# A change to a kernel

A Trainium2 kernel in raw Bass. Each change is traced through the code before it is run; then its result is given, and at the end why.

## The inputs

From the reference program:

~~~python
D_MODEL = 2048
BATCH = 1
SEQ = 256
DEPTH = 1
ATT_HEADS = 16
ATT_KV_HEADS = 2
HEAD_DIM = 64
ATT_WIDTH = ATT_HEADS * HEAD_DIM
KV_WIDTH = ATT_KV_HEADS * HEAD_DIM
GROUP = ATT_HEADS // ATT_KV_HEADS
WINDOW = 128
BLOCK = 128
ROT_DIM = HEAD_DIM // 4
ROPE_THETA = 500000.0
HG_HEADS = 8
HG_EXPAND = 128
HG_HEAD_V = 128
HG_F_WIDTH = HG_HEADS * HG_EXPAND
HG_V_WIDTH = HG_HEADS * HG_HEAD_V
CHUNK = 64
N_LB = DEPTH + 1
FFN_HIDDEN = ((8 * D_MODEL // 3 + 255) // 256) * 256
N_MOD = 6
IN_COLS = ATT_WIDTH + 2 * KV_WIDTH + 2 * HG_F_WIDTH + 2 * HG_V_WIDTH + 2 * D_MODEL
EPS = 1e-6
PLE_DIM = 256
ATT_HEAD_DIM = 64
ATT_WIDTH_2 = D_MODEL // 2
ATT_HEADS_2 = ATT_WIDTH_2 // ATT_HEAD_DIM
BAND_CHUNKS = 9
MAX_REL_DIST = 256
GLA_HEADS = 4
GLA_WIDTH = D_MODEL // 2
GLA_DV = GLA_WIDTH // GLA_HEADS
GLA_KEY_WIDTH = GLA_WIDTH // 2
GLA_DK = GLA_KEY_WIDTH // GLA_HEADS
GLA_GATE_RANK = 16
GLA_GATE_TAU = 16.0
MIX_WIDTH = ATT_WIDTH_2 + GLA_WIDTH
D_FF = 5632
CONV_WIDTH = 3
def setup_inputs(seed=0):
    out = dict(first_inputs(seed))
    for name, value in second_inputs(seed + 1).items():
        if name != "x":
            out[name + "_2"] = value
    return out
def setup_inputs(seed=0):
    import zlib
    import numpy as np
    out = dict(_drawn_inputs(seed))
    spreads = {}
    factors = {'attn_sinks': 2.68,
     'hg_lower_bounds': 3.502,
     'gla_norm_w_2': 3.563,
     'b_ffn_conv_2': 4.668,
     'norm_ple_w_2': 27.221,
     'att_rel_bias_2': 3.854}
    for name, (base, spread) in spreads.items():
        noise = np.random.default_rng([zlib.crc32(name.encode()), seed]).standard_normal(out[name].shape)
        drawn = base * np.exp(spread * noise) if base else spread * noise
        out[name] = __import__('jax').numpy.asarray(drawn.astype(out[name].dtype))
    for name, factor in factors.items():
        out[name] = (out[name] * factor).astype(out[name].dtype)
    return out
~~~

## The kernel

This version passes the check below. Parts that the changes do not touch are left out, as marked.

~~~python
from contextlib import ExitStack, contextmanager
import numpy as np
import concourse.bass as bass
from concourse import mybir
from concourse.alu_op_type import AluOpType as ALU
ACT = mybir.ActivationFunctionType
AX_X = mybir.AxisListType.X
F32 = mybir.dt.float32
F32R = mybir.dt.float32r
I32 = mybir.dt.int32
P = 128
TOK = 256
TT = TOK // P
D = 2048
KD = D // P
COLS = 512
KU = 4
EPS = 1e-6
ATT_H, KV_H, HD = 16, 2, 64
ATT_W, KV_W = ATT_H * HD, KV_H * HD
HG_H, HG_D = 8, 128
HG_W = HG_H * HG_D
CHUNK = 64
# ... lines 24 to 37 left out
RANK = 16
TAU = 16.0
PLE = 256
# ... lines 41 to 48 left out
LEVELS = [32, 16, 8, 4, 2, 1]
INV_FREQ = np.float32(ROPE_THETA) ** (-np.arange(0, 2 * ROT_HALF, 2, dtype=np.float32)
                                      / np.float32(2 * ROT_HALF))
ROUNDER = 12582912.0
TURN_PARTS = [6.28125, int((2 * np.pi - 6.28125) * 2 ** 21) / 2 ** 21]
TURN_PARTS.append(float(np.float32(2 * np.pi - sum(TURN_PARTS))))
FFN_PARTS = [(0, 6), (6, 5)]
class Phase:
    def __init__(self, plan, iters, groups, mod=None, quarters=False, pair0=0):
        self.iters, self.groups = iters, groups
        self.halves, self.units, self.end, self.items = [], [], [], []
        mod = mod or [0] * len(groups)
        self.mod_units = weight_units = 0
        self.split_at = []
# ... lines 63 to 76 left out
        if quarters:
# ... lines 78 to 81 left out
            groups = []
        head = next((g for g, x in enumerate(groups) if x is not None), 0)
        for g, group in enumerate(groups):
# ... lines 85 to 97 left out
            self.end.append(len(self.halves))
        self.mod_base = plan.mod_units
        plan.mod_units += iters * self.mod_units
        self.sums = [next(g for g in range(len(groups)) if sum(mod[:g + 1]) >= 4 * (n + 1))
                     for n in range(self.mod_units // 4)]
        self.buffers = 1 if iters > 1 and len(self.sums) == 1 else 2
        self.turn = -(-len(self.units) // 4) * 4
        self.n0 = plan.n
        plan.n += iters * self.turn
        self.split_turn = -(-weight_units // 2) * 4
        self.split0 = plan.split
        plan.split += iters * self.split_turn
        self.fill0, per = list(plan.fill), [0] * 4
        self.occ = []
        for j in range(len(self.units)):
            self.occ.append(per[j % 4])
            per[j % 4] += 1
        self.per = per
        plan.fill = [a + iters * b for a, b in zip(plan.fill, per)]
        self.q0, self.qper = list(plan.q), [0, 0]
        self.pair, self.use = [], []
        for g, group in enumerate(self.groups):
            p = (g + pair0) % 2
            self.pair.append(p)
            self.use.append(self.qper[p])
            if group is not None and not (quarters and g > 1):
                self.qper[p] += 1
        plan.q = [a + iters * b for a, b in zip(plan.q, self.qper)]
    def half(self, i, idx):
        if idx >= len(self.halves):
            i, idx = i + 1, idx - len(self.halves)
        g, j, h, _ = self.halves[idx]
        at = self.split_at[j] + h
        after = self.split_turn
        if idx + 1 < len(self.halves):
            after = self.split_at[self.halves[idx + 1][1]] + self.halves[idx + 1][2]
        full = 16 * (self.fill0[j % 4] + i * self.per[j % 4] + self.occ[j] + 1)
        return (self.split0 + i * self.split_turn + at, at % 4, after - at,
                2 * (self.n0 + i * self.turn + j) + h, j % 4, h, full, self.units[j][3])
    def vector_items(self, i, idx):
        if idx >= len(self.halves):
            i, idx = i + 1, idx - len(self.halves)
        at = next(n for n, x in enumerate(self.items) if x[1:] == ("half", idx))
        found = []
# ... lines 142 to 153 left out
    def unit_number(self, i, j):
        return self.n0 + i * self.turn + j
    def done(self, i, g):
        g_, j, h, _ = self.halves[self.end[g] - 1]
        return 4 + self.split0 + i * self.split_turn + self.split_at[j] + h + 1
    def free(self, i, g):
        p = self.pair[g]
        return 1 + self.q0[p] + i * self.qper[p] + self.use[g]
    def freed(self, i, g):
        return self.free(i, g) + 1
class Plan:
    def __init__(self):
        self.n, self.split, self.fill, self.q, self.mod_units = 0, 0, [0] * 4, [0, 0], 0
        full = (KD, COLS)
        half = (ATT_W // P, COLS)
        self.first = Phase(self, 1, [full, full, (KD, 2 * KV_W), full], quarters=True)
        self.mix_in = Phase(self, 1, [None] * 4 + [full] * 7
                            + [full, half] * (2 * D // COLS) + [full] * (D // COLS),
                            mod=[0] * 4 + [2, 2, 2, 1, 1, 2, 2] + [0] * 4 + [2, 1] * 3
                            + [3, 1] * 3 + [4, 4, 4, 3])
        self.up1, self.down1 = [], []
        for _, n in FFN_PARTS:
            self.up1.append(Phase(self, n, [full, full]))
            self.down1.append(Phase(self, 2, [(4 * n, COLS), (4 * n, COLS)], mod=[0, 4]))
# ... lines 178 to 189 stand in the diff
    (5, 0): [("rope", ALL_BANKS)],
    (5, 1): [("rope4", (1, 0, 0, 0))],
# ... lines 192 to 240 left out
SIDE_2 = {
# ... lines 242 to 251 left out
    (9, 1): [("attn1_t3", ALL_BANKS)],
    (9, 2): [("gate", (1, 1, 0, 0))],
# ... lines 254 to 259 stand in the diff
    (15, 1): [("heads1", ALL_BANKS)],
}
# ... lines 262 to 267 left out
def bank_uses(plan):
    uses = [("cols", (1, 0, 0, 0)), ("conv", (1, 1, 1, 1)), ("bias", (1, 0, 0, 0)), ("norm0", (2, 2, 2, 2)),
            ("ada", (4, 0, 0, 0)), ("first_kv", (0, 1, 0, 0)), ("first_qh", (0, 0, 1, 1))]
    for at in sorted(SIDE):
        uses += SIDE[at]
    uses += [
        ("norm1", (2, 2, 2, 2)), ("mod_down0", (0, 0, 0, 2)), ("mod_down1", (0, 0, 0, 2)),
        ("norm2", (2, 2, 2, 2))]
# ... lines 276 to 282 stand in the diff
    at, full, base, full_base = [0] * 4, [0] * 4, {}, {}
    for name, uses in bank_uses(plan):
        base[name], full_base[name] = tuple(at), tuple(full)
        at = [a + u for a, u in zip(at, uses)]
        if name not in UNCOUNTED:
            full = [a + u for a, u in zip(full, uses)]
# ... lines 289 to 296 left out
def build_program(nc, a, out):
    plan = Plan()
    bank0, bank_full0 = bank_bases(plan)
    with ExitStack() as ctx:
# ... lines 301 to 303 left out
        def sem(name):
            if name not in sems:
                sems[name] = ctx.enter_context(nc.semaphore(name))
            return sems[name]
        X0 = -(-nc.sbuf_base // 32) * 32
        x = sb("x", [P, TT, D])
        tokbuf = sb("tokbuf", [P, TT, D])
        h_hi = sb("h_hi", [P, KD, TOK], F32R)
        h_lo = sb("h_lo", [P, KD, TOK], F32R)
        raw = sb("raw", [P, 4, KU, COLS])
        w_hi = sb("w_hi", [P, 4, 2, COLS], F32R)
        w_lo = sb("w_lo", [P, 4, 2, COLS], F32R)
# ... lines 316 to 347 left out
        def place(name, kb, shape, dt=F32):
            size = 4
            for n in shape[1:]:
                size *= n
            assert kb * 1024 + size <= ARENA_KB * 1024, name
            return nc.alloc_sbuf_tensor_at(name, shape, dt, offset=ARENA0 + int(kb * 1024))
# ... lines 354 to 419 left out
        p_tok = place("p_tok", 60, [P, TT, PLE])
# ... lines 421 to 427 stand in the diff
        part_sq4 = place("part_sq4", 59, [P, TT, D // COLS])
        out_row = place("out_row", 48, [P, D])
# ... lines 430 to 435 stand in the diff
        split_hi, split_lo, w_used = sem("split_hi"), sem("split_lo"), sem("w_used")
        psum_free = [sem("psum_free0"), sem("psum_free1")]
        bank_full = [sem(f"bank_full{n}") for n in range(4)]
# ... lines 439 to 445 left out
        class Chain:
            def __init__(self, eng, name):
                self.eng, self.sem, self.n = eng, sem(name), 0
# ... lines 449 to 454 left out
        def filled(name, b, k=0):
            return bank_full0[name][b] + k + 1
# ... lines 457 to 466 left out
        def mod_bias_uses(ph, i, n):
            first, per = [0, 0], [0, 0]
# ... lines 469 to 537 left out
        def mod_pe(pe, ph, i, g, only=None):
            for n, due in enumerate(ph.sums):
# ... lines 540 to 543 left out
                stage, k = mod_bank(ph, i, n)
# ... lines 545 to 547 left out
                sum_pe(pe, mod_acc[place_][:, b, :], o, not 12 <= MOD_COLUMNS[mod_of(ph)][n] < 20
                       ).then_inc(bank_full[3], 1)
                pe.wait_ge(bank_full[3], filled(stage, 3, k))
                pe.sem_inc(sem("mod_summed"), 1)
        def mod_dve(dve, ph, i, g, only=None):
            for n, due in enumerate(ph.sums):
                if (due != g) if only is None else n != only:
                    continue
                stage, k = mod_bank(ph, i, n)
                dve.wait_ge(bank_full[3], filled(stage, 3, k))
# ... lines 558 to 564 left out
        def load_phase(sp, ph, source):
            with turns(sp, ph.iters) as i:
                for j, (g, k0, nk, ncol) in enumerate(ph.units):
                    if g == "mod":
                        load_mod(sp, ph, i, j, k0)
                        continue
                    sp.wait_ge(split_lo, 2 * ph.unit_number(i, j) + 2)
                    if ph.iters > 1:
                        sp.sem_inc(sem("slot_seen"), 1)
                    sp.dma_start(raw[:, j % 4, 0:nk, 0:ncol], source(i, g, k0, nk, ncol)
                                 ).then_inc(raw_full[j % 4], 16)
        def split_w_hi(act, ph, i, first, last):
            for idx in range(first, last):
                m, slot, inc, _, rs, h, full, ncol = ph.half(i, idx)
                act.wait_ge(raw_full[rs], full)
                act.wait_ge(w_used, m + 1)
                nc.scalar.activation(w_hi[:, slot, :, 0:ncol], raw[:, rs, 2 * h:2 * h + 2, 0:ncol],
                                     ACT.Copy).then_inc(split_hi, inc)
        def split_w_lo(dve, ph, i, first, last):
            for idx in range(first, last):
                m, slot, _, _, rs, h, full, ncol = ph.half(i, idx)
                for kind, turn, n, number, inc in ph.vector_items(i, idx):
                    if kind == "mod":
                        add_mod(dve, ph, turn, n, number, inc)
                        continue
                    dve.wait_ge(split_hi, m + 1)
                    nc.vector.tensor_tensor(w_lo[:, slot, :, 0:ncol],
                                            raw[:, rs, 2 * h:2 * h + 2, 0:ncol],
                                            w_hi[:, slot, :, 0:ncol].bitcast(F32),
                                            ALU.subtract).then_inc(split_lo, inc)
        def span(ph, g, final=False, part=None):
            first = (ph.end[g - 1] if g else 0) + 4
            last = ph.end[g] + 4
            if part is not None:
                first, last = first + part[0], first + part[1]
            if final:
                first, last = min(first, len(ph.halves)), min(last, len(ph.halves))
            return first, last
        def products(pe, ph, i, g, hi, lo, k_first=0, transposed=False, ready=None,
# ... lines 604 to 609 left out
            for idx in range(start + part[0], start + part[1]):
                _, slot, inc, m, _, _, _, ncol = ph.half(i, idx)
# ... lines 612 to 728 left out
        def first_h_act(act, q):
            act.wait_ge(sem("first_scaled"), q + 1)
            nc.scalar.activation(h_hi[:, 4 * q:4 * q + 4, :], tmp[:].rearrange("p a b t -> p (a b) t"),
                                 ACT.Copy).then_inc(sem("first_hi"), 1)
# ... lines 733 to 738 stand in the diff
        def transpose_pair_pe(pe, stage, src, b, r=None, first=0):
            pe.wait_ge(bank_free[b % 4], fill(stage, b % 4, b // 4))
            for k in range(2):
                for t in range(TT):
                    o = bank[:, b % 4, (2 * k + t) * P:(2 * k + t + 1) * P]
                    tile = src[:, t, (first + 2 * b + k) * P:(first + 2 * b + k + 1) * P]
                    if r is None:
                        mm = pe.transpose(o, tile, ident[:])
                    else:
                        mm = pe.matmul(o, tile, diag[:, t, :], start=(k == 0 and t == 0),
                                       stop=(k == 1 and t == 1), skip_group_check=True)
            mm.then_inc(bank_full[b % 4], 1)
        def normed_products(pe, ph, stage, r, transposed=False):
            for b in range(4):
                transpose_pair_pe(pe, stage, x, b, r)
            for h in range(KD // 2):
# ... lines 755 to 763 stand in the diff
                    nc.scalar.activation(hi[:, 2 * b:2 * b + 2, :], tmp[:, b % 2, :, :], ACT.Copy
                                         ).then_inc(sem(f"{stage}_hi"), 1)
                    continue
                act.wait_ge(bank_full[b % 4], filled(stage, b % 4, b // 4))
                if gain is None:
                    nc.scalar.activation(hi[:, 2 * b:2 * b + 2, :],
                                         bank[:, b % 4, :].rearrange("p (k t) -> p k t", k=2),
                                         ACT.Copy).then_inc(sem(f"{stage}_hi"), 1)
                    continue
                for k in range(2):
                    f = 2 * b + k
                    nc.scalar.activation(hi[:, f, :], bank[:, b % 4, k * TOK:(k + 1) * TOK],
                                         ACT.Identity, scale=gain[:, f:f + 1]
# ... lines 777 to 783 stand in the diff
                                        hi[:, 2 * b:2 * b + 2, :].bitcast(F32), ALU.subtract
                                        ).then_inc(bank_free[b % 4], 1)
            if shift is not None:
                for b in range(tiles // 2):
                    dve.wait_ge(bank_full[b % 4], filled(stage, b % 4, b // 4))
                    if b >= 2:
                        dve.wait_ge(bank_free[(b - 2) % 4], emptied(stage, (b - 2) % 4, (b - 2) // 4))
                    for k in range(2):
                        f = 2 * b + k
                        ins = nc.vector.tensor_scalar(
                            tmp[:, b % 2, k, :], bank[:, b % 4, k * TOK:(k + 1) * TOK],
                            gain[:, f:f + 1], shift[:, f:f + 1], ALU.mult, ALU.add)
                    ins.then_inc(sem(f"{stage}_scaled"), 1)
                    if b:
                        lower(b - 1)
                    if between and b > 4:
                        split_w_lo(dve, between, 0, b - 1, b)
                lower(tiles // 2 - 1)
                if between:
# ... lines 803 to 809 stand in the diff
                    nc.vector.tensor_tensor(lo[:, 2 * b:2 * b + 2, :],
                                            bank[:, b % 4, :].rearrange("p (k t) -> p k t", k=2),
                                            hi[:, 2 * b:2 * b + 2, :].bitcast(F32), ALU.subtract
                                            ).then_inc(bank_free[b % 4], 1)
                    continue
                dve.wait_ge(sem(f"{stage}_hi"), 2 * b + 2)
                for k in range(2):
                    f = 2 * b + k
                    ins = nc.vector.scalar_tensor_tensor(
                        lo[:, f, :], bank[:, b % 4, k * TOK:(k + 1) * TOK], gain[:, f:f + 1],
                        hi[:, f, :].bitcast(F32), ALU.mult, ALU.subtract)
                ins.then_inc(bank_free[b % 4], 1)
            if between:
                split_w_lo(dve, between, 0, 7, 8)
        def tile_ready(pe, stage, b):
            if isinstance(stage, list):
                stage, b = stage[b]
            pe.wait_ge(bank_free[b % 4], emptied(stage, b % 4, b // 4))
# ... lines 828 to 962 left out
        REC = [(HG_H, HG_D, qs, key, kend_t, scores, vh, state, fac[0]),
# ... lines 964 to 1088 left out
        W_pg, W_pp = weights("w_ple_gate_2"), weights("w_ple_proj_2")
        def cut(w, k0, nk, c0, ncol):
            return w[:, k0:k0 + nk, bass.ds(c0, ncol)]
# ... lines 1092 to 1096 left out
        at = 0
# ... lines 1098 to 1104 left out
        def gain_of(name):
            return cols[:, ROW[name]:ROW[name] + KD]
# ... lines 1107 to 1122 left out
        def _(sp):
# ... lines 1124 to 1158 left out
            for part, (g0, n) in enumerate(FFN_PARTS):
                load_phase(sp, plan.up1[part], lambda i, g, k0, nk, ncol: cut(
                    W_fi, k0, nk, (i + g0) * COLS + g * FFN, ncol))
                if part == 0:
                    sp.wait_ge(sem("x_ready"), 8)
# ... lines 1164 to 1167 left out
            def mix_in2_source(i, g, k0, nk, ncol):
                if g > 12:
                    return cut(W_out2, k0, nk, (g - 13) * COLS, ncol)
                c0 = [0, COLS, A2, A2 + COLS, 2 * A2, 2 * A2 + COLS, QG0, KG0, LR0, RG0, RG0 + COLS,
# ... lines 1172 to 1189 stand in the diff
                for n in range(2):
                    sp.wait_ge(sem(("result0", "result1", "result2")[t + t * n]), 1 if t else n + 1)
                    half = slice(n * D // 2, (n + 1) * D // 2)
                    sp.dma_start(o[:, t, half], tokbuf[:, t, half]).then_inc(sem("stored"), 16)
            sp.wait_ge(sem("stored"), 16 * 2 * TT)
        @block.scalar
        def _(act):
# ... lines 1197 to 1202 left out
            for b in range(KD // 2):
                act.wait_ge(bank_full[b % 4], filled("norm0", b % 4, b // 4))
# ... lines 1205 to 1365 left out
            for g in range(len(ph.groups)):
                for s, part in enumerate(parts(ph, g)):
# ... lines 1368 to 1383 left out
                    if g <= 12 and s == 2:
                        act.wait_ge(w_used, ph.done(0, g))
                        ps, free = psum[ph.pair[g]], psum_free[ph.pair[g]]
                        flat = ps[:].rearrange("p b (f t) -> p (b f) t", t=TOK)
                        if g < 2:
                            nc.scalar.activation(q2_t[:, 4 * g:4 * g + 4, :], flat, ACT.Copy,
                                                 scale=HD ** -0.5).then_inc(free, 1)
                        elif g < 4:
                            nc.scalar.activation(k2_t[:, 4 * (g - 2):4 * (g - 1), :], flat, ACT.Copy
                                                 ).then_inc(free, 1)
                        elif g < 6:
                            nc.scalar.activation(va[:, :, (g - 4) * COLS:(g - 3) * COLS], ps[:], ACT.Copy
                                                 ).then_inc(free, 1)
                        elif g == 6:
                            nc.scalar.activation(qg[:], flat, ACT.Copy).then_inc(free, 1)
                        elif g == 7:
                            nc.scalar.activation(kg[:], flat, ACT.Copy).then_inc(free, 1)
                        elif g == 8:
                            nc.scalar.activation(lr_tok[:], ps[:, :, 0:RANK], ACT.Copy).then_inc(free, 1)
                        elif g < 11:
                            nc.scalar.activation(
                                tokbuf[:, :, D // 2 + (g - 9) * COLS:D // 2 + (g - 8) * COLS],
                                ps[:], ACT.Silu).then_inc(free, 1)
                        else:
# ... lines 1408 to 1413 stand in the diff
                                             ).then_inc(bank_free[1], 1)
# ... lines 1415 to 1422 left out
                    if at == (14, 0):
# ... lines 1424 to 1429 stand in the diff
                    split_w_hi(act, ph, i, *span(ph, g))
                    act.wait_ge(psum_free[ph.pair[g]], ph.freed(i, g))
                    for t in range(TT):
                        nc.scalar.activation(junk[:, t * COLS:(t + 1) * COLS],
                                             x[:, t, bass.ds(i * 2 * COLS + g * COLS, COLS)],
# ... lines 1435 to 1443 stand in the diff
                    for g in range(2):
                        split_w_hi(act, ph, i, *span(ph, g, part=(begun, 8) if g == 0 else None))
                        act.wait_ge(w_used, ph.done(i, g))
# ... lines 1447 to 1458 left out
                if part == 0:
# ... lines 1460 to 1467 stand in the diff
                        split_w_hi(act, ph, i, *span(ph, g))
                        if part == 1:
                            act.wait_ge(psum_free[g], ph.freed(i, g))
                            for t in range(TT):
                                nc.scalar.activation(junk[:, t * COLS:(t + 1) * COLS],
                                                     x[:, t, bass.ds(i * 2 * COLS + g * COLS, COLS)],
# ... lines 1474 to 1491 stand in the diff
                if g:
# ... lines 1493 to 1498 left out
            for g in range(len(ph.groups)):
# ... lines 1500 to 1502 left out
                act.wait_ge(w_used, ph.done(0, g))
                if g > 1:
                    act.wait_ge(sem("ple_added"), g - 1)
                nc.scalar.activation(sig_p[:, g % 2], psum[g % 2][:], ACT.Sigmoid).then_inc(psum_free[g % 2], 1)
# ... lines 1507 to 1527 left out
        def _(dve):
# ... lines 1529 to 1774 left out
            for g in range(len(ph.groups)):
                for s, part in enumerate(parts(ph, g)):
# ... lines 1777 to 1787 left out
                    if at == (9, 2):
# ... lines 1789 to 1797 left out
                        for b in range(2):
                            dve.wait_ge(bank_free[b], emptied("gate", b))
# ... lines 1800 to 1802 left out
                    if at == (10, 1):
# ... lines 1804 to 1813 left out
                        chunks = lg[:].rearrange("p h (c e) -> p (h c) e", e=CHUNK)
                        nc.vector.tensor_tensor(
# ... lines 1816 to 1821 stand in the diff
                            "p h (c e) -> p h c e", e=CHUNK)[:, :, :, CHUNK - 1]).then_inc(sem("gla_fac"), 1)
                        nc.vector.scalar_tensor_tensor(qg[:], qg[:], GLA_DK ** -0.5, ebuf[0][:], ALU.mult, ALU.mult
# ... lines 1824 to 1843 left out
            with turns(dve, ph.iters) as i:
                for g in range(2):
                    split_w_lo(dve, ph, i, *span(ph, g, part=(0, 3)))
                    dve.wait_ge(w_used, ph.done(i, g))
                    xs = x[:, :, bass.ds(i * 2 * COLS + g * COLS, COLS)]
# ... lines 1849 to 1857 stand in the diff
                    for g in range(2):
                        split_w_lo(dve, ph, i, *span(ph, g, part=(begun, 8) if g == 0 else None))
# ... lines 1860 to 1871 left out
                        ins.then_inc(psum_free[g], 1)
                if part == 0:
# ... lines 1874 to 1881 stand in the diff
                        split_w_lo(dve, ph, i, *span(ph, g))
# ... lines 1883 to 1900 stand in the diff
                dve.wait_ge(sem("ple_added"), g + 1)
                nc.vector.tensor_tensor(tokbuf[:, :, part], xs,
                                        out_row[:, part].unsqueeze(1).to_broadcast([P, TT, COLS]), ALU.mult
                                        ).then_inc(sem("out_gained"), 1)
            split_w_lo(dve, ph, 0, *span(ph, last, True))
            part = slice(last * COLS, D)
# ... lines 1907 to 1913 stand in the diff
                nc.vector.tensor_tensor(tokbuf[:, t, part], xs, out_row[:, part], ALU.mult
# ... lines 1915 to 1920 left out
                for n in range(t, 2):
                    half = tokbuf[:, t, n * D // 2:(n + 1) * D // 2]
# ... lines 1923 to 1925 left out
        def _(pool):
            chain = Chain(pool, "pool_order")
            pool.sem_inc(sem("hid_lo"), 1)
            pool.sem_inc(sem("hid2_lo"), 1)
            pool.sem_inc(sem("hid_ready"), 1)
# ... lines 1931 to 2063 left out
        def _(pe):
# ... lines 2065 to 2191 left out
            for g in range(1, len(ph.groups)):
                for s, part in enumerate(parts(ph, g)):
# ... lines 2194 to 2210 left out
                    if at == (9, 0):
                        pe.wait_ge(psum_free[ph.pair[8]], ph.freed(0, 8))
                        pe.wait_ge(bank_free[1], fill("low_rank", 1))
                        for t in range(TT):
                            mm = pe.matmul(bank[0:RANK, 1, t * P:(t + 1) * P], lr_tok[:, t, :], ident[:],
                                           start=(t == 0), stop=(t == 1), skip_group_check=True)
                        mm.then_inc(bank_full[1], 1)
                    if at == (9, 2):
                        pe.wait_ge(bank_free[1], emptied("low_rank", 1))
                        pe.wait_ge(sem("w_up_g_full"), 16)
                        for f in range(GLA_H):
                            if f % 2 == 0:
                                pe.wait_ge(bank_free[f // 2], fill("gate", f // 2))
                            mm = pe.matmul(bank[:, f // 2, (f % 2) * TOK:(f % 2 + 1) * TOK],
                                           w_up_g[:, f * P:(f + 1) * P], gate_lr[:], start=(f % 2 == 0),
                                           stop=(f % 2 == 1), skip_group_check=True)
                            if f % 2:
                                mm.then_inc(bank_full[f // 2], 1)
                    if at == (10, 1):
                        pe.wait_ge(bank_free[0], emptied("attn1_v3", 0))
                        transpose_pe(pe, "att1", tokbuf, A2 // P)
                    if at == (11, 2):
# ... lines 2233 to 2238 stand in the diff
                        recurrence_updates_pe(pe, 1, (0, 1))
                    if at == (13, 1):
# ... lines 2241 to 2243 left out
                    if at == (15, 1):
                        pe.wait_ge(sem("heads1_ready"), 1)
                        transpose_pe(pe, "heads1", tokbuf, GLA_W // P, first=A2 // P)
            ph = plan.mix_out2
            with turns(pe, ph.iters) as i:
# ... lines 2249 to 2254 stand in the diff
                ph = plan.up2[part]
                if part == 0:
                    products(pe, ph, 0, 1, h_hi, h_lo, transposed=True)
# ... lines 2258 to 2287 stand in the diff
            for g in range(1, last):
                products(pe, ph, 0, g, h_hi, h_lo)
            products(pe, ph, 0, last, h_hi, h_lo, part=(0, 4))
            for t in range(TT):
                o = psum[ph.pair[last]][:, t, :]
                used = 0
                for idx in range(ph.end[last] - 4, ph.end[last]):
                    _, slot, inc, m, *_ = ph.half(0, idx)
                    used += inc
                    if t == 0:
                        pe.wait_ge(split_lo, 8 + m + 1)
                    for kk in range(2):
                        k = ph.halves[idx][3] + kk
                        wh, wl = w_hi[:, slot, kk, :], w_lo[:, slot, kk, :]
                        xh, xl = h_hi[:, k, t * P:(t + 1) * P], h_lo[:, k, t * P:(t + 1) * P]
                        pe.matmul(o, xh, wh, start=False, stop=False, skip_group_check=True)
                        pe.matmul(o, xh, wl, start=False, stop=False, skip_group_check=True)
                        mm = pe.matmul(o, xl, wh, start=False, stop=k == KD - 1, skip_group_check=True)
                if t == 0:
                    mm.then_inc(sem("ple_tile"), 1)
                else:
                    mm.then_inc(w_used, used)
# ... lines 2310 to 2331 left out
~~~

## The check

Each version is built for the chip and then run in the instruction-level simulator with its race detector on. The run must end, and the outputs must be finite and agree with the reference within bounds. A version can fail by a data race, a semaphore race, a deadlock, NaN or inf, wrong values, a read of memory that it has not written, or a refusal by the build. The simulator fills memory that was never written with NaN and refuses most reads of bytes that still belong to an earlier tile.

## Change 1, to the kernel above

~~~diff
--- before.py
+++ after.py
@@ -178,12 +178,12 @@
         self.mix_in2 = Phase(self, 1, [full] * 8 + [(KD, RANK)] + [full] * 4
                              + [half] * (D // COLS))
         self.mix_out2 = Phase(self, D // COLS // 2, [half, half], pair0=1)
+        self.proj = [Phase(self, 1, [(2 * PLE // P, COLS // 2)] * 2, pair0=1)]
         self.up2, self.down2 = [], []
         for _, n in FFN_PARTS:
             self.up2.append(Phase(self, n, [full, full]))
             self.down2.append(Phase(self, 2, [(4 * n, COLS), (4 * n, COLS)]))
-        self.proj = Phase(self, 1, [(2 * PLE // P, COLS)] * 2)
-        self.q = [n + 1 for n in self.q]
+        self.proj.append(Phase(self, 1, [(2 * PLE // P, COLS // 2)] * 2))
         self.ple = Phase(self, 1, [full] * (D // COLS))
 ALL_BANKS = (1, 1, 1, 1)
 SIDE = {
@@ -254,6 +254,7 @@
     (10, 0): [("attn1_v3", (1, 0, 0, 0))],
     (10, 1): [("att1", ALL_BANKS)],
     (11, 2): [("gla", (1, 1, 0, 0)), ("rec1_k", (0, 0, 1, 1))],
+    (12, 1): [("ple", (1, 0, 0, 0))],
     (13, 0): [("rec1_u0", (1, 1, 0, 0)), ("rec1_u1", (0, 0, 1, 1))],
     (13, 1): [("rec1_u2", (1, 1, 0, 0))],
     (14, 0): [("rec1_o", ALL_BANKS)],
@@ -276,7 +277,7 @@
     for at in sorted(SIDE_2):
         uses += SIDE_2[at]
     return uses + [
-        ("norm3", (2, 2, 2, 2)), ("ple", (1, 0, 0, 0)),
+        ("norm3", (2, 2, 2, 2)),
         ("norm4", (2, 2, 2, 2))]
 UNCOUNTED = ("first_kv", "first_qh")
 def bank_bases(plan):
@@ -421,7 +422,6 @@
         p_hi = place("p_hi", 62, [P, PLE // P, TOK], F32R)
         p_lo = place("p_lo", 64, [P, PLE // P, TOK], F32R)
         junk_p = place("junk_p", 0, [P, D])
-        proj = place("proj", 8, [P, 4, TT, COLS])
         sig_p = place("sig_p", 24, [P, 2, TT, COLS])
         out_sq = place("out_sq", 32, [P, TT, D // COLS])
         part_sq = place("part_sq", 49, [P, 2, TT, D // COLS])
@@ -430,6 +430,7 @@
         psum = [ctx.enter_context(nc.psum_tensor(f"psum{n}", [P, 2, COLS], F32)) for n in range(2)]
         bank = ctx.enter_context(nc.psum_tensor("bank", [P, 4, COLS], F32))
         whole = tmp[:].rearrange("p t b c -> p t (b c)")
+        proj = [tokbuf[:, :, c * COLS:(c + 1) * COLS] for c in range(4)]
         merged_att = [tokbuf[:, :, 0:COLS], tokbuf[:, :, COLS:2 * COLS], merged_2[:],
                       tmp[:].rearrange("p t b c -> p t (b c)")]
         raw_full = [sem(f"raw_full{n}") for n in range(4)]
@@ -733,6 +734,23 @@
         def first_unit(q, g):
             at = 2 * (len(plan.first.groups) * q + g)
             return at, at + 2
+        def proj_products(pe, n):
+            ph = plan.proj[n]
+            for idx in range(len(ph.halves)):
+                j, c = idx // 2, idx % 2
+                _, slot, inc, m, *_ = ph.half(0, idx)
+                pe.wait_ge(split_lo, 8 + m + 1)
+                if c == 0:
+                    pe.wait_ge(psum_free[ph.pair[j]], ph.free(0, j))
+                for k in range(2):
+                    wh, wl = w_hi[:, slot, k, 0:COLS // 2], w_lo[:, slot, k, 0:COLS // 2]
+                    for t in range(TT):
+                        o = psum[ph.pair[j]][:, t, c * COLS // 2:(c + 1) * COLS // 2]
+                        xh, xl = p_hi[:, k, t * P:(t + 1) * P], p_lo[:, k, t * P:(t + 1) * P]
+                        pe.matmul(o, xh, wh, start=k == 0 and c == 0, stop=False, skip_group_check=True)
+                        pe.matmul(o, xh, wl, start=False, stop=False, skip_group_check=True)
+                        mm = pe.matmul(o, xl, wh, start=False, stop=k == 1 and c == 1, skip_group_check=True)
+                mm.then_inc(w_used, inc)
         def transpose_pe(pe, stage, src, tiles, r=None, first=0):
             for b in range(tiles // 2):
                 transpose_pair_pe(pe, stage, src, b, r, first)
@@ -755,9 +773,9 @@
                 products(pe, ph, 0, 0, h_hi, h_lo, transposed=transposed, ready=stage, part=(h, h + 1))
                 if h < 4:
                     transpose_pair_pe(pe, stage, x, 4 + h, r)
-        def split_act(act, stage, hi, tiles, gain=None, shift=None, between=None):
+        def split_act(act, stage, hi, tiles, gain=None, shift=None, between=None, ahead=4):
             for b in range(tiles // 2):
-                if between and b > 4:
+                if between and b > ahead:
                     split_w_hi(act, between, 0, b - 1, b)
                 if shift is not None:
                     act.wait_ge(sem(f"{stage}_scaled"), b + 1)
@@ -777,7 +795,7 @@
                                          ).then_inc(sem(f"{stage}_hi"), 1)
             if between:
                 split_w_hi(act, between, 0, 7, 8)
-        def split_dve(dve, stage, hi, lo, tiles, gain=None, shift=None, between=None):
+        def split_dve(dve, stage, hi, lo, tiles, gain=None, shift=None, between=None, ahead=4):
             def lower(b):
                 dve.wait_ge(sem(f"{stage}_hi"), b + 1)
                 nc.vector.tensor_tensor(lo[:, 2 * b:2 * b + 2, :], tmp[:, b % 2, :, :],
@@ -803,7 +821,7 @@
                     split_w_lo(dve, between, 0, 7, 8)
                 return
             for b in range(tiles // 2):
-                if between and b > 4:
+                if between and b > ahead:
                     split_w_lo(dve, between, 0, b - 1, b)
                 if gain is None:
                     dve.wait_ge(sem(f"{stage}_hi"), b + 1)
@@ -1172,18 +1190,25 @@
                       VG0, VG0 + COLS][g]
                 return cut(W_in2, k0, nk, c0, ncol)
             load_phase(sp, plan.mix_in2, mix_in2_source)
+            def load_proj(n):
+                ph = plan.proj[n]
+                for j in range(2):
+                    sp.wait_ge(split_lo, 2 * ph.unit_number(0, j) + 2)
+                    for c in range(2):
+                        sp.dma_start(raw[:, j % 4, 2 * c:2 * c + 2, 0:COLS // 2],
+                                     cut(W_pp, 0, 2, (2 * n + j) * COLS + c * COLS // 2, COLS // 2)
+                                     ).then_inc(raw_full[j % 4] if c else sem("proj_piece"), 16)
+                        if c == 0:
+                            sp.wait_ge(sem("proj_piece"), 16 * (2 * n + j + 1))
             load_phase(sp, plan.mix_out2, lambda i, g, k0, nk, ncol: cut(
                 W_out2, k0 + A2 // P, nk, i * 2 * COLS + g * COLS, ncol))
+            load_proj(0)
             for part, (g0, n) in enumerate(FFN_PARTS):
                 load_phase(sp, plan.up2[part], lambda i, g, k0, nk, ncol: cut(
                     W_fu2, k0, nk, (i + g0) * COLS + g * FFN, ncol))
                 load_phase(sp, plan.down2[part], lambda i, g, k0, nk, ncol: cut(
                     W_fd2, 4 * g0 + k0, nk, i * 2 * COLS + g * COLS, ncol))
-            ph = plan.proj
-            for j in range(2):
-                sp.wait_ge(split_lo, 2 * ph.unit_number(0, j) + 2)
-                sp.dma_start(raw[:, j % 4].rearrange("p (k a) c -> p k (a c)", a=2),
-                             cut(W_pp, 0, 2, 2 * j * COLS, 2 * COLS)).then_inc(raw_full[j % 4], 16)
+            load_proj(1)
             load_phase(sp, plan.ple, lambda i, g, k0, nk, ncol: cut(W_pg, k0, nk, g * COLS, ncol))
             o = out.rearrange("b (t p) d -> p (b t) d", p=P)
             for t in range(TT):
@@ -1408,6 +1433,12 @@
                             act.wait_ge(bank_full[3], filled("attn1_s3", 3))
                             nc.scalar.activation(vg[:, :, (g - 11) * COLS:(g - 10) * COLS], ps[:], ACT.Copy
                                                  ).then_inc(free, 1)
+                    if at == (12, 0):
+                        act.wait_ge(bank_full[1], filled("gate", 1))
+                        act.dma_start(p_tok[:], a["p_2"].rearrange("l b (t p) c -> p (l b t) c", p=P)
+                                      ).then_inc(sem("p_full"), 16)
+                    if at == (12, 1):
+                        split_act(act, "ple", p_hi, 2)
                     if at == (9, 0):
                         act.wait_ge(bank_full[1], filled("low_rank", 1))
                         nc.scalar.activation(gate_lr[:], bank[0:RANK, 1, 0:TOK], ACT.Copy
@@ -1424,6 +1455,11 @@
                         recurrence_squares_act(act, 1)
                     if at == (15, 1):
                         split_act(act, "heads1", h_hi[:, A2 // P:, :], GLA_W // P)
+            def proj_act(n, j):
+                ph = plan.proj[n]
+                act.wait_ge(w_used, ph.done(0, j))
+                nc.scalar.activation(proj[2 * n + j], psum[ph.pair[j]][:], ACT.Copy
+                                     ).then_inc(psum_free[ph.pair[j]], 1)
             ph = plan.mix_out2
             with turns(act, ph.iters) as i:
                 for g in range(2):
@@ -1435,9 +1471,10 @@
                                              ACT.Square, accum_out=part_sq[:, 0, t, bass.ds(i * 2 + g, 1)]
                                              ).then_inc(sem("part_squares5"), 1)
                     act.wait_ge(sem("part_squares5"), 2 * (2 * i + g + 1))
-            split_act(act, "norm3", h_hi, KD, gain_of("norm_ffn_w_2"), between=plan.up2[0])
-            act.dma_start(p_tok[:], a["p_2"].rearrange("l b (t p) c -> p (l b t) c", p=P)
-                          ).then_inc(sem("p_full"), 16)
+            split_w_hi(act, plan.up2[0], 0, 0, 2)
+            proj_act(0, 1)
+            split_act(act, "norm3", h_hi, KD, gain_of("norm_ffn_w_2"), between=plan.up2[0], ahead=2)
+            proj_act(0, 0)
             for part, (g0, n) in enumerate(FFN_PARTS):
                 ph = plan.up2[part]
                 def up2_act(i, begun=0):
@@ -1460,8 +1497,6 @@
                     up2_act(0, 4)
                 with turns(act, ph.iters, 1 - part) as i:
                     up2_act(i)
-                if part == 1:
-                    split_act(act, "ple", p_hi, 2)
                 ph = plan.down2[part]
                 with turns(act, ph.iters) as i:
                     for g in range(2):
@@ -1474,18 +1509,13 @@
                                                      ACT.Square, accum_out=part_sq4[:, t, bass.ds(i * 2 + g, 1)]
                                                      ).then_inc(sem("part_squares6"), 1)
                             act.wait_ge(sem("part_squares6"), 2 * (2 * i + g + 1))
-            def proj_act(n):
-                act.wait_ge(w_used, plan.proj.done(0, n // 2))
-                nc.scalar.activation(proj[:, n], psum[n % 2][:], ACT.Copy).then_inc(psum_free[n % 2], 1)
             act.wait_ge(psum_free[1], plan.down2[1].freed(1, 1))
             act.dma_start(out_row[:], a["final_norm_w_2"].partition_broadcast(P)
                           ).then_inc(sem("out_row_full"), 16)
-            for t in range(TT):
-                proj_act(t)
-            for g in range(2):
-                split_w_hi(act, plan.proj, 0, *span(plan.proj, g))
-                proj_act(2 + g)
-            split_act(act, "norm4", h_hi, KD, gain_of("norm_ple_w_2"), between=plan.ple)
+            split_w_hi(act, plan.ple, 0, 0, 2)
+            proj_act(1, 0)
+            split_act(act, "norm4", h_hi, KD, gain_of("norm_ple_w_2"), between=plan.ple, ahead=2)
+            proj_act(1, 1)
             ph = plan.ple
             def out_squares_act(g):
                 act.wait_ge(sem("ple_added"), g + 1)
@@ -1816,6 +1846,8 @@
                             k_end[:].rearrange("p h (c e) -> p (h c) e", e=CHUNK),
                             chunks[:, :, CHUNK - 1:CHUNK].to_broadcast([P, GLA_H * TOK // CHUNK, CHUNK]), chunks,
                             ALU.subtract).then_inc(sem("gla_diff"), 1)
+                    if at == (12, 1):
+                        split_dve(dve, "ple", p_hi, p_lo, 2)
                     if at == (11, 1):
                         dve.wait_ge(sem("gla_exp"), 1)
                         nc.vector.tensor_copy(ends[:, 1, 0:GLA_H], ebuf[0][:].rearrange(
@@ -1849,9 +1881,11 @@
                     pair = ph.pair[g]
                     nc.vector.tensor_tensor(xs, xs, psum[pair][:], ALU.add).then_inc(psum_free[pair], 1)
                     split_w_lo(dve, ph, i, *span(ph, g, part=(3, 4)))
+            dve.sem_inc(split_lo, 4)
             part_sums_dve(dve, 5, part_sq[:, 0])
             normed_dve(dve, 5)
-            split_dve(dve, "norm3", h_hi, h_lo, KD, gain_of("norm_ffn_w_2"), between=plan.up2[0])
+            split_w_lo(dve, plan.up2[0], 0, 0, 2)
+            split_dve(dve, "norm3", h_hi, h_lo, KD, gain_of("norm_ffn_w_2"), between=plan.up2[0], ahead=2)
             for part, (g0, n) in enumerate(FFN_PARTS):
                 ph = plan.up2[part]
                 def up2_dve(i, begun=0):
@@ -1874,8 +1908,6 @@
                     up2_dve(0, 4)
                 with turns(dve, ph.iters, 1 - part) as i:
                     up2_dve(i)
-                if part == 1:
-                    split_dve(dve, "ple", p_hi, p_lo, 2)
                 ph = plan.down2[part]
                 with turns(dve, ph.iters) as i:
                     for g in range(2):
@@ -1883,18 +1915,18 @@
                         dve.wait_ge(w_used, ph.done(i, g))
                         xs = x[:, :, bass.ds(i * 2 * COLS + g * COLS, COLS)]
                         nc.vector.tensor_tensor(xs, xs, psum[g][:], ALU.add).then_inc(psum_free[g], 1)
+            dve.sem_inc(split_lo, 4)
             part_sums_dve(dve, 6, part_sq4[:])
-            split_w_lo(dve, plan.proj, 0, *span(plan.proj, 0))
             normed_dve(dve, 6)
-            split_w_lo(dve, plan.proj, 0, *span(plan.proj, 1))
-            split_dve(dve, "norm4", h_hi, h_lo, KD, gain_of("norm_ple_w_2"), between=plan.ple)
+            split_w_lo(dve, plan.ple, 0, 0, 2)
+            split_dve(dve, "norm4", h_hi, h_lo, KD, gain_of("norm_ple_w_2"), between=plan.ple, ahead=2)
             ph = plan.ple
             dve.wait_ge(sem("out_row_full"), 16)
             last = len(ph.groups) - 1
             for g in range(last):
                 split_w_lo(dve, ph, 0, *span(ph, g, True, part=(0 if g else 4, 8)))
                 dve.wait_ge(psum_free[g % 2], ph.freed(0, g))
-                chain(nc.vector.tensor_tensor(sig_p[:, g % 2], sig_p[:, g % 2], proj[:, g], ALU.mult))
+                chain(nc.vector.tensor_tensor(sig_p[:, g % 2], sig_p[:, g % 2], proj[g], ALU.mult))
                 part = slice(g * COLS, (g + 1) * COLS)
                 xs = x[:, :, part]
                 nc.vector.tensor_tensor(xs, xs, sig_p[:, g % 2], ALU.add).then_inc(sem("ple_added"), 1)
@@ -1907,7 +1939,7 @@
             for t in range(TT):
                 gated = sig_p[:, last % 2, t]
                 dve.wait_ge(sem("sig_tile"), t + 1)
-                chain(nc.vector.tensor_tensor(gated, gated, proj[:, last, t], ALU.mult))
+                chain(nc.vector.tensor_tensor(gated, gated, proj[last][:, t, :], ALU.mult))
                 xs = x[:, t, part]
                 nc.vector.tensor_tensor(xs, xs, gated, ALU.add).then_inc(sem("ple_added"), 1)
                 dve.wait_ge(sem("ple_added"), last + t + 1)
@@ -2233,6 +2265,9 @@
                         pe.wait_ge(sem("gla_fac"), 3)
                         gram("gla", ebuf[1], qg, 2)
                         recurrence_keys_pe(pe, 1, 1)
+                    if at == (12, 1):
+                        pe.wait_ge(sem("p_full"), 16)
+                        transpose_pe(pe, "ple", p_tok, 2)
                     if at == (13, 0):
                         for n in (11, 12):
                             pe.wait_ge(psum_free[ph.pair[n]], ph.freed(0, n))
@@ -2249,6 +2284,8 @@
                 for g in range(2):
                     products(pe, ph, i, g, h_hi[:, A2 // P:, :], h_lo[:, A2 // P:, :],
                              ready="heads1" if g == 0 else None)
+            tile_ready(pe, "ple", 0)
+            proj_products(pe, 0)
             pe.wait_ge(sem("normed"), 8)
             normed_products(pe, plan.up2[0], "norm3", 5, transposed=True)
             for part, (g0, n) in enumerate(FFN_PARTS):
@@ -2258,30 +2295,11 @@
                 with turns(pe, ph.iters, 1 - part) as i:
                     for g in range(2):
                         products(pe, ph, i, g, h_hi, h_lo, transposed=True)
-                if part == 1:
-                    pe.wait_ge(sem("p_full"), 16)
-                    transpose_pe(pe, "ple", p_tok, 2)
                 ph = plan.down2[part]
                 with turns(pe, ph.iters) as i:
                     for g in range(2):
                         products(pe, ph, i, g, hid_hi, hid_lo, hidden=(sem("hid2_lo"), g0 + 2, g))
-            tile_ready(pe, "ple", 0)
-            ph = plan.proj
-            for n in range(4):
-                _, slot, inc, m, *_ = ph.half(0, n)
-                k = n % 2
-                pe.wait_ge(split_lo, 8 + m + 1)
-                for c in range(2):
-                    if k == 0:
-                        pe.wait_ge(psum_free[c], ph.free(0, c) + n // 2)
-                    wh, wl = w_hi[:, slot, c, :], w_lo[:, slot, c, :]
-                    for t in range(TT):
-                        o = psum[c][:, t, :]
-                        xh, xl = p_hi[:, k, t * P:(t + 1) * P], p_lo[:, k, t * P:(t + 1) * P]
-                        pe.matmul(o, xh, wh, start=k == 0, stop=False, skip_group_check=True)
-                        pe.matmul(o, xh, wl, start=False, stop=False, skip_group_check=True)
-                        mm = pe.matmul(o, xl, wh, start=False, stop=k == 1, skip_group_check=True)
-                mm.then_inc(w_used, inc)
+            proj_products(pe, 1)
             pe.wait_ge(sem("normed"), 10)
             normed_products(pe, plan.ple, "norm4", 6)
             ph, last = plan.ple, len(plan.ple.groups) - 1
~~~

### Trace

1. Hunks in order.
- `Plan`: `proj` becomes two phases of two groups `(4, 256)`, one after `mix_out2` (`pair0=1`), one after `down2`; the extra bump of `q` goes.
- `SIDE_2`, `bank_uses`: the `ple` use of bank 0 moves to (12, 1).
- `place("proj")` goes; `proj[c]` is `tokbuf[:, :, c*512:(c+1)*512]`.
- `proj_products`: new PE loop on `psum[pair]`, `split_lo`, `psum_free`, `w_used`.
- `split_act`, `split_dve`: parameter `ahead`.
- SP: `load_proj`, two DMAs per unit into `raw`, new semaphore `proj_piece`.
- ACT: `p_tok` load at (12, 0), `ple` split at (12, 1), `proj_act(n, j)`, two halves split before `norm3` and `norm4`.
- DVE: `ple` split at (12, 1), two `dve.sem_inc(split_lo, 4)`, reads of `proj[g]`.
- PE: `ple` transpose at (12, 1), `proj_products` 0 and 1.

2. Shapes of a `proj` phase. `ph.unit_number(0, j)` and `j, c = idx // 2, idx % 2` give two units and four halves. `turn` is 4 and `split_turn` is 4. With N for `n0` of `proj[0]`, the halves carry m = 2N to 2N+3 and `up2[0]` starts at m = 2N+8. Does the load match the products? Piece c lands in `raw[:, j, 2c:2c+2, 0:256]`, holding both k tiles of columns `(2n+j)*512 + c*256`. Half h = c goes to `w_hi[:, slot, k, 0:256]`, and the output is columns `c*256` onward of the group's pair. The columns agree with `proj[2n+j]`.

3. Two DMAs per slot. `proj_piece` waits run 16, 32, 48, 64, each with one DMA in flight, since SP waits before it issues the second piece. `raw_full[j]` therefore rises once per unit and only after both pieces landed, as `fill` counts.

4. Who splits the `proj[0]` halves? The last `span` of `mix_out2` is `end[0]+4` to `end[1]+4`, idx 8 to 11, which `half` maps to turn i+1, idx 0 to 3: raw slots 0 and 1, `full` one fill higher, `ncol` 512. Columns 256:512 of `raw` hold earlier weights, written bytes, and PE reads only `0:COLS // 2`. Harmless. `down2[1]` does the same for `proj[1]`.

5. PSUM flags. Each t is its own 2 KiB bank. `start=k == 0 and c == 0` fires once per bank. The Trainium skill, "PSUM — Partial Sum Buffer", states that the first-matmul flag clears the written bits of the whole bank and that a later group on disjoint columns finds them clear and overwrites. So c = 1, k = 0 overwrites columns 256:512 and the rest accumulate. The sums are right.

6. `psum_free` counts. The old plan added 2 per pair in one place; the new one adds 1 per pair twice, and each `proj_act` increments once. `proj[0]` has group 1 on pair 0; `proj_act(0, 1)` frees it before `normed_products` needs it for `up2[0]` group 0. `proj_act(0, 0)` frees pair 1 after `split_act`, whose last split (half 7) needs only half 3 of group 0 used. For `proj[1]` the pairs are 0, 1 and the order is `proj_act(1, 0)`, then `(1, 1)`. No cycle among these lines.

7. `ahead=2`. Halves 0, 1 are split first; b = 3 to 7 give halves 2 to 6; the tail gives 7. At b = 3 the slot was released by `proj` half 2; at b = 5 half 4 needs product h = 0, which needs tile 0 and half 0, both issued earlier. All eight halves are covered once.

8. The count on `split_lo`. From `pe.wait_ge(split_lo, 8 + m + 1)` the four `proj[0]` halves raise it to 2N+9, 2N+10, 2N+11, 2N+12. `up2[0]` half 0 needs 2N+17, so a gap of 4 must be filled, and `dve.sem_inc(split_lo, 4)` makes 2N+16. The total agrees. The single increments come from `vector_items`, whose deciding lines are left out, but the printed waits fix these values.

9. When does that increment fire? Its neighbour before it on DVE is `split_w_lo(dve, ph, i, *span(ph, g, part=(3, 4)))`, which on the last trip (i = 1, g = 1) is idx 11, `proj` half 3: a `tensor_tensor` that reads `raw[:, 1, 2:4]`, writes `w_lo[:, 3]` and increments `split_lo` on completion. No `dve.wait_ge(split_lo, ...)` stands between the two. The same skill page states that a sequencer-only instruction waits only for earlier instructions to be dispatched, so an increment on it is no completion signal. The kernel's own `mod_pe` guards against this: `pe.wait_ge(bank_full[3], ...)` precedes `pe.sem_inc(sem("mod_summed"), 1)`. Here the +4 and the +1 are unordered: the value goes 2N+11, 2N+15, 2N+16, or 2N+11, 2N+12, 2N+16.

10. Who waits inside that range? PE at idx 3 of `proj_products` waits for 8 + (2N+3) + 1 = 2N+12, then reads `w_lo[:, 3, k, 0:256]`. SP, loading unit 1 of `up2[0]` (number N+5), waits for 2(N+5)+2 = 2N+12, then overwrites `raw[:, 1]`. Both waits are meant for the completion of half 3, and the +4 meets both while that `tensor_tensor` is in flight. SP's wait for 2N+14 is likewise passed at 2N+15 or at 2N+16. This is a wait that two unordered increments can meet, and behind it an unordered read of `w_lo` and write of `raw`.

11. The second `dve.sem_inc(split_lo, 4)` follows `split_w_lo`, a wait on `w_used` and the add into `x`. That wait, `ph.done(1, 1)`, covers the last half of `down2[1]`, not the `proj[1]` halves split just before, so it gives no wait on half 3 either; this site comes later in the run.

12. `tokbuf` as `proj`. The `att1` and `heads1` transposes read it on PE before the `proj` matmuls, and `proj_act` waits on `w_used` from those matmuls, which complete in order on TensorE. DVE reads `proj[g]` after `psum_free` from the sigmoid and overwrites the same columns only after `dve.wait_ge(sem("ple_added"), g + 1)`. Whether the second FFN uses `tokbuf` in between is in lines left out.

13. The early `p` path. `p_tok` (60 KB), `p_hi` (62) and `p_lo` (64) are now written during `mix_in2`; the DMA waits on `filled("gate", 1)` and PE on `p_full`. The other tenants of those arena bytes are left out, as is the release of bank 0 by `gla`. ACT, DVE and PE all place the `ple` stage at (12, 1), matching the `SIDE_2` entry, and `tile_ready(pe, "ple", 0)` precedes the first read of `p_lo`.

14. Weighing. Shapes, flags and counts close, and no printed line deadlocks. The fault the printed lines show is the bare `dve.sem_inc(split_lo, 4)` after `mix_out2`, unordered with the completion increment just ahead of it. The ambiguity of the waits at 2N+12 exists on every schedule; the data race on `w_lo[:, 3]` and `raw[:, 1]` follows from it and ranks second. The forecast is a semaphore race on `split_lo`.

Verdict before the run: it fails with a semaphore race (chance of passing: 20 in 100).

### Result

The version failed with a semaphore race.

~~~text
SemaphoreRace: DVE (I-8111) increments semaphore 105:split_lo from 764 to 768 and is not ordered after PE (I-18201)'s wait for it >= 761, which can be met by DVE (I-8086) (incremented it to 761) and also by this update: on hardware the wait may pass after either.
~~~

## Trying a fix

Step 9 found this fault. With 2N = 752, DVE's bare +4 is the message's 764 to 768; the PE wait named is 2N+9 = 761, `proj_products` half 0, earlier than step 10's 2N+12. Step 11's second site needs the same wait on DVE's own completions.

~~~diff
--- before.py
+++ after.py
@@ -1882,4 +1882,5 @@
                     nc.vector.tensor_tensor(xs, xs, psum[pair][:], ALU.add).then_inc(psum_free[pair], 1)
                     split_w_lo(dve, ph, i, *span(ph, g, part=(3, 4)))
+            dve.wait_ge(split_lo, 8 + 2 * plan.proj[0].unit_number(0, 2))
             dve.sem_inc(split_lo, 4)
             part_sums_dve(dve, 5, part_sq[:, 0])
@@ -1916,4 +1917,5 @@
                         xs = x[:, :, bass.ds(i * 2 * COLS + g * COLS, COLS)]
                         nc.vector.tensor_tensor(xs, xs, psum[g][:], ALU.add).then_inc(psum_free[g], 1)
+            dve.wait_ge(split_lo, 8 + 2 * plan.proj[1].unit_number(0, 2))
             dve.sem_inc(split_lo, 4)
             part_sums_dve(dve, 6, part_sq4[:])
~~~

Each new wait asks for 2N+12, 764 at the first site, which the four halves already issued on DVE reach alone, so no cycle arises. The +4 then follows every increment that the waits at 2N+9 to 2N+12 count, which makes it safe for them. The second site assumes the same count for `proj[1]`. The main risk is a fault hidden so far: left-out uses of `tokbuf` or of the arena bytes of `p_tok`, `p_hi` and `p_lo`. Chance of passing: 77 in 100.

The patched version passed the check.

The pass confirms that the wait on `split_lo` before each +4 removes the reported race, with the whole change kept; the patched version was not run on a chip. It cures the fault: the waits up to 2N+12 count all four halves, so no smaller count would do. It gives up DVE's going past the +4 while any of the four halves is in flight. The second site, mended by the same patch, was not tested alone.

## Why change 1 failed

The rule that decides the case is this: an update that can meet a wait, and that the wait did not count, races with it if it is ordered neither after the wait nor after the increments that the wait counted.

The Trainium skill, "PSUM — Partial Sum Buffer", states that a sequencer-only increment follows dispatch, not completion. On a chip PE could therefore read `w_lo`, and SP refill `raw`, before a split finishes (not run).

In the kernel before the change, the printed split increments ride on `then_inc(split_lo, inc)`, and no bare +4 follows them.

The trace in hindsight. The trace's forecast was right, and step 9 decided it; the message and the pass bear out the counts of step 8.

Step 9 is false in giving two orders only, "the value goes 2N+11, 2N+15, 2N+16, or 2N+11, 2N+12, 2N+16": nothing orders the completions of halves 0 to 2 before the +4 either, so it can start from 2N+8. Steps 10 and 14 therefore named the waits at 2N+12, while the reported wait is PE's at 2N+9.

Step 8 took the single increments from the printed waits, since the deciding lines of `vector_items` are left out. Steps 12 and 13 left `tokbuf` and the arena tenants open; the patched version leaves those accesses as they were and passed in the simulator.

To carry over. When a change pads a counting semaphore with a bare `sem_inc` on an engine whose instructions also increment it on completion, check that the engine first waits for those completions, or that the pad is ordered after every wait that it could meet without being counted. Test every wait up to the padded value, starting from the earliest increment that nothing orders before the pad.
